# Two modulated transformer blocks with differential, latent, indexed and causal attention

A Trainium2 kernel in Tile, and a series of changes to it. Each change is traced through the code, then its result is given.

The kernel streams weights in pieces through `raw` tiles (7 slots) on the sync DMA queue, splits each one that a `Group` uses into a high and a low F32R part on ScalarE and VectorE, and multiplies them with equally split activations on TensorE. `Group.mm` accumulates each group in two PSUM tiles of tag "ps", with tokens on partitions in mode "B" and weight columns on partitions in mode "A". `ModPiece` forms modulation vectors outside TensorE: a product with `s_row` and a sum over the free dimension, done by GpSimd with ScalarE or by VectorE alone. Attention and much of the rope, transposes and normalisation run as generators in `bg`, advanced by `bg.step()` between the matmuls. Tile derives the semaphores from the accesses in code order, and gives out slots per tag.

## The inputs

The reference program's inputs, by name, type and shape:

~~~text
x: float32 [1, 256, 2048]
c: float32 [1, 2048]
positions: int32 [1, 256]
w_ada: float32 [1, 2048, 12288]
b_ada: float32 [1, 12288]
g_norm_mix: float32 [1, 2048]
w_in: float32 [1, 2048, 3904]
lambda_q1: float32 [1, 64]
lambda_k1: float32 [1, 64]
lambda_q2: float32 [1, 64]
lambda_k2: float32 [1, 64]
g_diff_sub: float32 [1, 128]
g_q_a: float32 [1, 512]
w_q_b: float32 [1, 512, 1536]
g_kv_a: float32 [1, 256]
w_kv_b: float32 [1, 256, 2048]
w_out: float32 [1, 2048, 2048]
g_norm_ffn: float32 [1, 2048]
w_ff1: float32 [1, 2048, 8192]
w_ff2: float32 [1, 8192, 2048]
g_final: float32 [2048]
c_2: float32 [1, 2048]
w_ada_2: float32 [1, 2048, 12288]
b_ada_2: float32 [1, 12288]
g_pre_mix_2: float32 [1, 2048]
g_post_mix_2: float32 [1, 2048]
w_in_2: float32 [1, 2048, 11344]
w_moba_out_2: float32 [1, 1024, 2048]
w_dsa_out_2: float32 [1, 1024, 2048]
w_o_2: float32 [1, 2048, 2048]
g_pre_ffn_2: float32 [1, 2048]
g_post_ffn_2: float32 [1, 2048]
w_ff1_2: float32 [1, 2048, 8192]
w_ff2_2: float32 [1, 8192, 2048]
~~~

## The kernel

This version passes the check below. Parts that the changes do not touch are left out, as marked.

~~~python
from collections import defaultdict
from contextlib import ExitStack
import numpy as np
import concourse.bass as bass
import concourse.tile as tile
from concourse import mybir
from concourse._compat import with_exitstack
F32 = mybir.dt.float32
F32R = mybir.dt.float32r
I32 = mybir.dt.int32
AF = mybir.ActivationFunctionType
ALU = mybir.AluOpType
AX = mybir.AxisListType
P = 128
D = 2048
T = 256
FF = 8192
CW = 512
EPS = 1e-6
NEG = -1.0e30
TAKEN = -3.0e38
LAMBDA_INIT = 0.8 - 0.6
N_BIG = 13
N_SMALL = 11
N_RAW = 7
N_SPLIT = 4
EDGE = 2
WARM = (16, 24, 48, 6)
MLA_ORDER = (("q", 0), ("q", 1), ("kv", 0), ("kv", 1), ("q", 2), ("kv", 2), ("q", 3), ("kv", 3))
N_HALF = 1
N_FAR = 2
LEAD = (4, 100)
N_LAG = 1
N_NEAR = 3
COL_WAIT = 4
GATE_WAIT = 4
POOL_OF = (0, 1, 3, 4, 6)
N_SLACK = 0
POOL_START = (0, 2, 4)
HELD = (8, 8, 10, 12, 12, 14)
REST = ("q_lat", "kv_lat", "dv0", "dq1", "dk1", "dv1")
DIFF = (4, 0, 1, 2, 1, 2, 3, 5, 8, 9, 12, 13, 14, 18, 19, 20)
MLA = (3, 0, 1, 2, 4, 7, 8, 10, 11, 12)
CAUSAL = (4, 0, 1, 2, 3, 6, 7, 10, 11, 12)
PLACE = (4, 10, 16, 24, 24, 0)
def _constants():
    f = np.float32
    pieces, where, at = [], {}, 0
    def put(name, v):
        nonlocal at
        v = np.ascontiguousarray(v.reshape(P, -1).astype(f))
        where[name] = (at, v.shape[1])
        at += v.shape[1]
        pieces.append(v)
    put("ident", np.eye(P))
    row = np.arange(P)
    causal = np.where(row[None, :] <= row[:, None], 0.0, NEG)
    put("mask", np.concatenate([causal, np.zeros((P, P)), causal], axis=1))
    def inv(dim, theta):
        return (f(1.0) / (f(theta) ** (np.arange(0, dim, 2, dtype=f) / f(dim)))).astype(f)
    put("inv_d", np.tile(inv(16, 500000.0), (P, 1)))
    put("inv_m", np.tile(inv(64, 10000.0), (P, 1)))
# ... lines 63 to 73 left out
CONST, CONST_AT = _constants()
VECTORS = (
# ... lines 76 to 80 left out
VECTOR_AT = {name: (b, sum(n for _, n in block[:i]))
             for b, block in enumerate(VECTORS) for i, (name, _) in enumerate(block)}
LAMBDAS = ("lambda_q1", "lambda_k1", "lambda_q2", "lambda_k2")
def _vectors(inputs):
    out = []
    for block in VECTORS:
        rows = [inputs[name].reshape(n, P) for name, n in block]
        rows.append(np.zeros((P - sum(n for _, n in block), P), np.float32))
        out += rows
    out += [np.concatenate([inputs[name].reshape(-1) for name in LAMBDAS]).reshape(2, P)]
    return np.concatenate(out, axis=0)
CUTS = {
    "w_in": [CW] * 7 + [320], "w_q_b": [384] * 4, "w_in_2": [CW] * 14 + [80] + [CW] * 8,
}
BY_COLUMN = ("w_ada", "w_ada_2")
def cut(name, w):
    rows, cols = w.shape
    out, c = [], 0
    if name in BY_COLUMN:
        return w.reshape(2, rows // 2, cols // P, P).transpose(2, 0, 3, 1).reshape(-1)
    for n in CUTS.get(name, [CW] * (cols // CW)):
        out.append(w[:, c:c + n].reshape(rows // 256, 2, P, n).transpose(0, 2, 1, 3).reshape(-1))
        c += n
    assert c == cols
    return np.concatenate(out)
class Cut:
    def __init__(self, ap, rows):
        self.ap, self.rows = ap, rows
# ... lines 109 to 111 left out
    def columns(self, col, half):
        n = self.rows // 4
        at = self.rows * col + half * 2 * n * P
        return bass.AP(tensor=self.ap.tensor, offset=self.ap.offset + at, ap=[[2 * n, P], [n, 2], [1, n]])
class Task:
    def __init__(self, gen):
        self.gen = gen
        self.at = 0
        self.done = False
    def run(self, now):
        try:
            self.at = now + (next(self.gen) or 1)
        except StopIteration:
            self.done = True
class Background:
    def __init__(self):
        self.near, self.far = [], []
        self.now = 0
# ... lines 130 to 143 left out
    def add_near(self, gen):
        t = Task(gen)
        self.near.append(t)
        return t
    def add_far(self, gen):
        t = Task(gen)
        self.far.append(t)
        return t
# ... lines 152 to 160 left out
def tile_two_blocks(ctx: ExitStack, tc: tile.TileContext, a, const_in, out):
    nc = tc.nc
    consts = ctx.enter_context(tc.tile_pool(name="consts", bufs=1))
    sb = ctx.enter_context(tc.tile_pool(name="sb", bufs=1))
    psum = ctx.enter_context(tc.tile_pool(name="psum", bufs=1, space=bass.MemoryType.PSUM))
    ctx.enter_context(tc.manual_schedule())
    bg = Background()
    def big(name, shape, dt=F32):
        return sb.tile([P] + shape, dt, name=name, tag="big", bufs=N_BIG)
    def small(name, shape, dt=F32):
        return sb.tile([P] + shape, dt, name=name, tag="small", bufs=N_SMALL)
    def tiny(name, n, dt=F32):
        return sb.tile([P, n], dt, name=name, tag="tiny", bufs=24)
    def ps_mm(name):
        return psum.tile([P, CW], F32, name=name, tag="ps", bufs=8)
    def ps_sc(name):
        return psum.tile([P, CW], F32, name=name, tag="ps", bufs=8)
    def ps_tr(name):
        return psum.tile([P, CW], F32, name=name, tag="ps", bufs=8)
    cst = consts.tile([P, CONST.shape[1]], F32, name="cst")
# ... lines 181 to 194 left out
    s_row = consts.tile([P, D], F32, name="s_row")
    vec_col = consts.tile([P, 3, P], F32, name="vec_col")
# ... lines 197 to 206 left out
    s_col = consts.tile([P, 2, 16], F32, name="s_col")
# ... lines 208 to 223 left out
    lam = consts.tile([P, 1], F32, name="lam")
    g_sub = consts.tile([P, 1], F32, name="g_sub")
    rope_d = consts.tile([P, 2, 3, 8], F32, name="rope_d")
    rope_m = consts.tile([P, 2, 3, 32], F32, name="rope_m")
    cols = {(b, m, w): consts.tile([P, 16], F32, name=f"col{b}{m}{w}")
            for b in range(2) for m in range(2) for w in ("shift", "gain")}
    pos = consts.tile([P, 2], F32, name="pos")
    pos_i = consts.tile([2, P], I32, name="pos_i")
# ... lines 232 to 248 left out
    def columns():
        turn_rows(1)
        turn_rows(2)
        yield from square_x()
        nc.vector.tensor_scalar(g_sub, vec("g_diff_sub", 0, 1), 1.0 - LAMBDA_INIT, None, op0=ALU.mult)
        pos_f = small("pos_f", [P])
        nc.scalar.activation(pos_f[:2], pos_i, AF.Copy)
        s = tiny("ssx", 2)
        nc.vector.reduce_sum(s, ss_x, axis=AX.X)
        yield
        chain = inv_rms_steps(s, 2, D)
        while True:
            try:
                next(chain)
                next(chain)
            except StopIteration as e:
                r = e.value
                break
            yield
        S["h"] = StartActs(r)
        S["h"].turn(0)
        yield
        p3 = ps_tr("pos_t")
        nc.tensor.transpose(p3[:, :2], pos_f[:2], ident[:2, :2])
        nc.vector.tensor_copy(pos, p3[:, :2])
# ... lines 274 to 365 left out
    def square_sum(src, dst):
        junk = small("junk", [src.free_size() if hasattr(src, "free_size") else src.shape[-1]])
        nc.scalar.activation(junk, src, AF.Square, accum_out=dst)
    def rope(dst, src, name, t, heads, half):
        cos, sin = tables(name, t)
        full = [P, heads, 2, half]
        r1 = small("r1", [heads, 2, half])
        r2 = small("r2", [heads, 2, half])
        nc.vector.tensor_mul(r1, src, cos[:, None, None, :].to_broadcast(full))
        for s in range(2):
            nc.vector.tensor_mul(r2[:, :, s], src[:, :, 1 - s],
                                 sin[:, s][:, None, :].to_broadcast([P, heads, half]))
        nc.vector.tensor_add(dst, r1, r2)
# ... lines 379 to 393 left out
        def __init__(self, name, nk, made=None):
            self.name, self.tiles, self.made = name, [None] * (-(-nk // 4)), made
# ... lines 396 to 408 left out
    class NormActs(Acts):
        def __init__(self, name, src, rstd, gain, shift):
            super().__init__(name, 16)
            self.src, self.rstd, self.gain, self.shift = src, rstd, gain, shift
            self.done = [0, 0]
            self.r = {}
            self.scaled = {}
        def prepare(self, t):
            if t not in self.r:
# ... lines 418 to 420 left out
                yield
        def scale(self, j, t):
            if j > 3 or (j, t) in self.scaled:
                return
            xs = self.scaled[j, t] = small("xs", [CW])
            nc.vector.tensor_scalar(xs, self.src[t][:, j * CW:(j + 1) * CW], self.r[t], None, op0=ALU.mult)
        def chunk(self, j, t):
# ... lines 428 to 434 left out
            yield
            k, sl = 4 * j, slice(t * P, (t + 1) * P)
            yield from split_scaled(ps, self.hi(k, 4)[:, :, sl], self.lo(k, 4)[:, :, sl],
                                    self.gain[:, k:k + 4], self.shift[:, k:k + 4])
# ... lines 439 to 448 left out
        def upto(self, j, t):
            while self.done[t] <= min(3, j):
                self.done[t] += 1
                finished(self.chunk(self.done[t] - 1, t))
# ... lines 453 to 457 left out
    class StartActs(Acts):
        def __init__(self, r):
            super().__init__("h1", 16)
            self.r, self.ps, self.ready = r, {}, 0
        def turn(self, e):
            xs = small("xs", [2, T])
            for t in range(2):
                nc.vector.tensor_scalar(xs[:, t], x[t][:, e * T:(e + 1) * T], self.r[:, t:t + 1], None, op0=ALU.mult)
            ps = self.ps[e] = ps_tr("h_t")
            for kk in range(2):
                for t in range(2):
                    nc.tensor.transpose(ps[:, kk * T + t * P:kk * T + (t + 1) * P],
                                        xs[:, t, kk * P:(kk + 1) * P], ident)
        def modulate(self, e):
            for kind in ("shift", "gain"):
# ... lines 473 to 476 left out
            for i in range(2):
                nc.scalar.activation(tmp[:, i], ps[:, i * T:(i + 1) * T], AF.Identity,
                                     bias=cols[0, 0, "shift"][:, k + i:k + i + 1],
                                     scale=cols[0, 0, "gain"][:, k + i:k + i + 1])
            yield
            nc.vector.tensor_copy(self.hi(k, 2), tmp)
# ... lines 483 to 489 left out
    class Group:
        def __init__(self, name, w, row, nk, col, n, acts, post=None, pre=None, mode="B", post_t=None,
                     head=False, tail=None, ks=None):
            self.k0, self.k1 = ks or (0, nk)
            self.name, self.w, self.row, self.nk, self.col, self.n = name, w, row, nk, col, n
            self.acts, self.post, self.pre, self.mode, self.post_t = acts, post, pre, mode, post_t
            self.head, self.tail = head, tail
        def begin(self):
            if self.pre is not None:
                self.pre()
            self.x = self.acts()
            self.ps = [ps_mm(f"{self.name}_{i}") for i in range(2)]
        def mm(self, k, wh, wl, ts):
            for t in ts:
                self.x.need(k, t)
            xh, xl = self.x.hi(k), self.x.lo(k)
            s, e = k == self.k0, k == self.k1 - 1
            mm = nc.tensor.matmul
            if self.mode == "B":
                for t in ts:
                    o = self.ps[t][:, :self.n]
                    xht = xh[:, t * P:(t + 1) * P]
                    mm(o, xht, wh, start=s, stop=False)
                    mm(o, xht, wl, start=False, stop=False)
                    mm(o, xl[:, t * P:(t + 1) * P], wh, start=False, stop=e)
                return
            t0, t1 = ts[0] * P, (ts[-1] + 1) * P
            s, e = s and ts[0] == 0, e and ts[-1] == 1
            nc_, w0 = (-(-self.n // P), P) if self.mode == "A" else (2, self.n // 2)
            for c in range(nc_):
                sl = slice(c * w0, min(c * w0 + P, self.n))
                o = self.ps[c // 2][:sl.stop - sl.start, (c % 2) * T + t0:(c % 2) * T + t1]
                mm(o, wh[:, sl], xh[:, t0:t1], start=s and c % 2 == 0, stop=False)
                mm(o, wh[:, sl], xl[:, t0:t1], start=False, stop=False)
                mm(o, wl[:, sl], xh[:, t0:t1], start=False, stop=e and (c % 2 == 1 or c == nc_ - 1))
            if self.mode == "C":
                rest = w0 - P
                whr = wh.rearrange("p (a c) -> p a c", a=2)[:, :, P:]
                wlr = wl.rearrange("p (a c) -> p a c", a=2)[:, :, P:]
                for t in range(2):
                    o = self.ps[1][:, t * 2 * rest:(t + 1) * 2 * rest].rearrange("p (a c) -> p a c", a=2)
                    xht = xh[:, t * P:(t + 1) * P]
                    mm(o, xht, whr, start=s and t == 0, stop=False)
                    mm(o, xht, wlr, start=False, stop=False)
                    mm(o, xl[:, t * P:(t + 1) * P], whr, start=False, stop=e and t == 1)
    def keep_warm(n):
        if n:
            ps = ps_mm("warm")
            for _ in range(n):
                nc.tensor.matmul(ps[:, :P], ident, ident, start=True, stop=True)
    class Piece:
        room = 1
        def __init__(self, g, k0, nk):
            self.g, self.k0, self.nk = g, k0, nk
            r = g.row + k0 * P
            self.src = g.w.piece(r, nk, g.col, g.n)
            self.n = g.n
            self.lo = None
        def process(self):
            self.hi = sb.tile([P, self.nk, self.n], F32R, name="wh", tag="wh", bufs=N_SPLIT + 1)
            nc.scalar.activation(self.hi, self.raw, AF.Copy)
        def finish(self):
            self.lo = sb.tile([P, self.nk, self.n], F32R, name="wl", tag="wl", bufs=N_SPLIT)
            nc.vector.tensor_sub(self.lo, self.raw, self.hi)
            del self.raw
    def consume(pieces):
        g = pieces[0].g
        if pieces[0].k0 == g.k0 and not g.head:
            g.begin()
        last = pieces[-1].k0 + pieces[-1].nk == g.k1
        if len(pieces) == 1:
            p = pieces[0]
            for i in range(p.nk):
                g.mm(p.k0 + i, p.hi[:, i], p.lo[:, i], (0, 1))
                bg.step()
            if last and g.post_t is not None:
                for t in range(2):
                    finished(g.post_t(g.ps[t], t))
        else:
            for t in range(2):
                for p in pieces:
                    for i in range(p.nk):
                        g.mm(p.k0 + i, p.hi[:, i], p.lo[:, i], (t,))
                        if i % 2:
                            bg.step()
                if last and g.post_t is not None:
                    if t == 0 or "next" not in S:
                        finished(g.post_t(g.ps[t], t))
                    else:
# ... lines 579 to 586 left out
    def wait_steps(n=4):
        if n:
            yield n
# ... lines 590 to 593 left out
    class Modulation:
        def __init__(self, blk, sec, j, nb=4):
            self.blk, self.sec, self.j, self.nb = blk, sec, j, nb
            self.w = a["w_ada" if blk == 0 else "w_ada_2"]
            self.kind = ("shift", "gain", "gate")[sec % 3]
            self.auto = True
            self.pieces = [ModPiece(self, k) for k in range(0, 4 * nb, 2)]
            self.done = False
        def column(self, src):
            blk, m, nb = self.blk, self.sec // 3, self.nb
# ... lines 604 to 606 left out
            if self.kind == "gain":
                g = (("g_norm_mix", "g_norm_ffn"), ("g_pre_mix_2", "g_pre_ffn_2"))[blk][m]
                nc.vector.scalar_tensor_tensor(dst, dst, 1.0, vec(g, c, nb), op0=ALU.add, op1=ALU.mult)
            elif self.kind == "gate" and blk == 1:
                nc.vector.tensor_mul(dst, dst, vec(("g_post_mix_2", "g_post_ffn_2")[m], c, nb))
        def finish(self):
            blk, m, j, acc = self.blk, self.sec // 3, self.j, self.acc
            yield from wait_steps(COL_WAIT)
            both = tiny("acc4", self.nb)
            nc.vector.tensor_add(both, acc[:, :self.nb], acc[:, self.nb:])
            yield
            self.column(both)
            if self.kind == "gate":
                yield GATE_WAIT
                ps = ps_tr("gate_ps")
                for i in range(4):
                    nc.tensor.transpose(ps[:, i * P:(i + 1) * P], both[:, i:i + 1].to_broadcast([P, P]), ident)
                yield 2
                if (blk, m) not in gates:
                    gates[blk, m] = big(f"gate{blk}{m}", [D])
                nc.scalar.activation(gates[blk, m][:, j * CW:(j + 1) * CW], ps, AF.Copy)
            del self.acc
            self.done = True
    class ModPiece:
        n, nk, room = CW, 2, 1
        def __init__(self, mod, k0):
            self.mod, self.k0 = mod, k0
            self.at = k0 // 4, k0 // 2 % 2
            self.pool = k0 // 2 in POOL_OF
            self.src = mod.w.columns(mod.sec * D + (mod.j * mod.nb + self.at[0]) * P, self.at[1])
        def process(self):
            mod, (i, half) = self.mod, self.at
            if self.k0 == 0:
                mod.acc = tiny("acc8", 2 * mod.nb)
            raw = self.raw.rearrange("p a b -> p (a b)")
            row = s_row[:, half * D // 2:(half + 1) * D // 2]
            dst = mod.acc[:, mod.nb * half + i:mod.nb * half + i + 1]
            if self.pool:
                nc.gpsimd.tensor_mul(raw, raw, row)
                nc.scalar.activation(raw, raw, AF.Copy, accum_out=dst)
            else:
                nc.vector.scalar_tensor_tensor(raw, raw, 1.0, row, op0=ALU.mult, op1=ALU.mult, accum_out=dst)
            del self.raw
            if self.k0 == 4 * mod.nb - 2 and mod.auto:
                bg.add_near(mod.finish())
    class Call:
        room = 0
        def __init__(self, load, process):
            self.load, self.process = load, process
    def load(p):
        if isinstance(p, Call):
            p.load()
            return
        p.raw = sb.tile([P, 2, CW], F32, name="raw", tag="raw", bufs=N_RAW)[:, :p.nk, :p.n]
        nc.sync.dma_start(p.raw, p.src)
    gates = {}
    S = {}
    def to_heads(src, dst, h0, t, n=4):
        ps = ps_tr("hd_t")
        for i in range(n):
            nc.tensor.transpose(ps[:, i * P:(i + 1) * P], src[:, i * P:(i + 1) * P], ident)
        yield
        nc.scalar.activation(dst[:, h0:h0 + n, t * P:(t + 1) * P],
                             ps[:, :n * P].rearrange("p (h q) -> p h q", h=n), AF.Copy)
    def neg_max(src, dst, scale):
        m = tiny("mx", dst.shape[-1])
        nc.vector.reduce_max(m, src, axis=AX.X)
        nc.vector.tensor_scalar(dst, m, -scale, None, op0=ALU.mult)
    def attn_causal(heads, qT, kT, v, msk, acts, scale):
        msk = msk()
        st = {}
        tiles = ((0, slice(0, P)), (1, slice(P, 3 * P)))
        def scores(h):
            ps = st[h, "ps"] = ps_sc("s")
            nc.tensor.matmul(ps[:, 0:P], qT[:, h, 0:P], kT[:, h, 0:P], start=True, stop=False)
            nc.tensor.matmul(ps[:, P:3 * P], qT[:, h, P:T], kT[:, h, :], start=False, stop=True)
        def top(h):
            s = st[h, "e"] = small("s", [3 * P])
# ... lines 685 to 687 left out
            for t, sl in tiles:
                nc.vector.reduce_max(mx[:, t:t + 1], s[:, sl], axis=AX.X)
            nc.vector.tensor_scalar(nm, mx, -scale, None, op0=ALU.mult)
        def expo(h):
            s, nm = st[h, "e"], st.pop((h, "nm"))
            sm = st[h, "sm"] = tiny("sm", 2)
            for t, sl in tiles:
                nc.scalar.activation(s[:, sl], s[:, sl], AF.Exp, bias=nm[:, t:t + 1], scale=scale,
                                     accum_out=sm[:, t:t + 1])
        def norm(h):
# ... lines 698 to 701 left out
        def turn(h):
            s = st.pop((h, "e"))
            ps = st[h, "ps"] = ps_tr("p_t")
            for i in range(3):
                nc.tensor.transpose(ps[:, i * P:(i + 1) * P], s[:, i * P:(i + 1) * P], ident)
        def copy(h):
            pT = st[h, "pT"] = small("pT", [3 * P])
            nc.scalar.activation(pT, st.pop((h, "ps"))[:, :3 * P], AF.Copy)
        def values(h):
            pT = st.pop((h, "pT"))
            ps = st[h, "ps"] = ps_sc("o")
            nc.tensor.matmul(ps[:, 0:T], v[:, 0, h * P:(h + 1) * P], pT[:, 0:T], start=True, stop=False)
            nc.tensor.matmul(ps[:, P:T], v[:, 1, h * P:(h + 1) * P], pT[:, T:3 * P], start=False, stop=True)
        yield from pipeline(heads, CAUSAL[0], list(zip(CAUSAL[1:], (
            scores, top, expo, norm, turn, copy, values, *split_parts(st, acts)))))
# ... lines 717 to 723 left out
    def pipeline(items, period, parts, ready=lambda item: True):
# ... lines 725 to 737 left out
        yield
    def softmax_parts(st, scale):
        def top(i):
            nm = st[i, "nm"] = tiny("nm", 2)
# ... lines 742 to 750 left out
    def turn_parts(st):
# ... lines 752 to 761 left out
        return turn, copy
    def attn_mla(qn, kn, kr, v, acts):
        scale = 192.0 ** -0.5
        st = {}
# ... lines 766 to 857 left out
    def copy_values(v, j):
        def post(ps, held=None):
            for t in range(2):
                put(v()[:, t, j * CW:(j + 1) * CW], ps[t], held, t)
        return post
# ... lines 863 to 867 left out
    def lazily(name, shape):
        def get():
            if name not in S:
                S[name] = big(name, shape)
            return S[name]
        return get
    order = []
    mods = []
    def add(*groups):
        lists = [pieces_of(g) for g in groups]
        if len(lists) > 1:
            while any(lists):
                for l in lists:
                    for _ in range(2):
                        order.append([l.pop(0)])
            return
        l, g = lists[0], groups[0]
        if g.head and g.mode == "B":
            order.append([l.pop(0) for _ in range(EDGE)])
        edge = EDGE if g.tail is not None else 0
        order.extend([p] for p in l[:len(l) - edge])
        if edge:
            order.append(l[len(l) - edge:])
# ... lines 891 to 893 left out
    ss_x = consts.tile([P, 2, 4], F32, name="ss_x")
# ... lines 895 to 902 left out
    start_mods = {}
    def get(name):
        return lambda: S[name]
    def lat_post(name, dim, gname):
        def post(ps, held):
            for t in range(2):
                nc.vector.tensor_add(ps[t][:, :held.shape[2]], ps[t][:, :held.shape[2]], held[:, t])
            s = tiny("sl", 2)
            for t in range(2):
                square_sum(ps[t][:, :dim], s[:, t:t + 1])
            r = inv_rms(s, 2, dim)
            xs = []
            for t in range(2):
                l = small("lat", [dim])
                nc.scalar.activation(l, ps[t][:, :dim], AF.Copy, scale=r[:, t:t + 1])
                xs.append(l)
            if name == "ckv":
                kr = small("kr", [2, 192])
                nc.vector.memset(kr, 0.0)
                for t in range(2):
                    rope(kr[:, t, 64:128].rearrange("p (h s d) -> p h s d", h=1, s=2),
                         ps[t][:, 256:320].rearrange("p (h s d) -> p h s d", h=1, s=2), "m", t, 1, 32)
            else:
                kr = None
            def later():
                yield from wait_steps()
                nk = dim // P
                acts = S[name] = Acts(name, nk)
                for k2 in range(0, nk, 2):
                    pst = ps_tr("lat_t")
                    for kk in range(2):
                        for t in range(2):
                            nc.tensor.transpose(pst[:, kk * T + t * P:kk * T + (t + 1) * P],
                                                xs[t][:, (k2 + kk) * P:(k2 + kk + 1) * P], ident)
                    yield
                    finished(split_scaled(pst, acts.hi(k2, 2), acts.lo(k2, 2), vec(gname, k2, 2), None))
                    yield
                if kr is not None:
                    S["mla_kr"] = small("mla_kr", [2, T])
                    pst = ps_tr("kr_t")
                    for i, lo in enumerate((64, 0)):
                        for t in range(2):
                            nc.tensor.transpose(pst[:, i * T + t * P:i * T + (t + 1) * P],
                                                kr[:, t, lo:lo + P], ident)
                    yield
                    nc.scalar.activation(S["mla_kr"].rearrange("p a b -> p (a b)"), pst, AF.Copy)
                    yield
            S["t_" + name] = bg.add_near(later())
# ... lines 951 to 953 left out
        def post(ps, held=None):
            src = []
            for t in range(2):
                q = small("dq", [CW])
                put(q, ps[t], held, t)
                src.append(q)
            def later():
                yield 1
                for t in range(2):
                    v = src[t].rearrange("p (h d) -> p h d", d=64)[:, :, 0:16].rearrange("p h (s d) -> p h s d", s=2)
                    rope(v, v, "d", t, 8, 8)
                yield from wait_steps()
                for t in range(2):
                    yield from to_heads(src[t], dst(), 4 * j, t)
                    yield
            S["t_" + name] = bg.add_near(later())
        return post
    def q_b_post(i):
        qn = lazily("mla_qn", [8, T])
        def post(ps):
            nc.scalar.activation(qn()[:, 2 * i:2 * i + 2].rearrange("p a b -> p (a b)"), ps[0], AF.Copy)
            qr = small("qr", [2, P])
            for t in range(2):
                rope(qr[:, t].rearrange("p (h s d) -> p h s d", h=2, s=2),
                     ps[1][:, t * P:(t + 1) * P].rearrange("p (h s d) -> p h s d", h=2, s=2), "m", t, 2, 32)
            def later():
                yield from wait_steps()
                pst = ps_tr("qr_t")
                for t in range(2):
                    nc.tensor.transpose(pst[:, t * P:(t + 1) * P], qr[:, t], ident)
                yield
                if i % 2 == 0:
                    S["mla_qr", i // 2] = small("mla_qr", [2, T])
                nc.scalar.activation(S["mla_qr", i // 2][:, i % 2], pst[:, :T], AF.Copy)
                yield
            S["t_qb", i] = bg.add_near(later())
            if i == 0:
                acts = acts_of("o_mla", 8)()
                def run():
                    while ("kvb", 0) not in S:
                        yield
                    yield from wait_for(S["t_qb", 0], S["t_ckv"])
                    yield from attn_mla(S["mla_qn"], S["mla_kn"], S["mla_kr"], S["mla_v"], acts)
                    for n in ("mla_qn", "mla_kn", "mla_v", "mla_kr", ("mla_qr", 0), ("mla_qr", 1)):
                        del S[n]
                S["t_mla"] = bg.add_far(run())
# ... lines 1000 to 1002 left out
        def post(ps):
            nc.scalar.activation(kn()[:, 2 * i:2 * i + 2].rearrange("p a b -> p (a b)"), ps[0], AF.Copy)
            nc.scalar.activation(v()[:, :, i * T:(i + 1) * T],
                                 ps[1].rearrange("p (t c) -> p t c", t=2), AF.Copy)
            S["kvb", i] = True
        return post
    def acts_of(name, nk):
        def get():
            if name not in S:
                S[name] = Acts(name, nk, set())
            return S[name]
        return get
    def wait_for(*tasks):
        while not all(t.done for t in tasks):
            yield
    def diff_half(half):
        waits = (S["t_dq"], S["t_dk"])
        def run():
            yield from wait_for(*waits)
            yield from attn_diff(half, S["dq"], S["dk"], S["dv"], acts_of("o_diff", 8)())
        S["t_diff"] = bg.add_far(run())
    def dv_post(j):
        base = copy_values(lazily("dv", [2, 8 * P]), j)
        def post(ps, held=None):
            base(ps, held)
            diff_half(j)
# ... lines 1029 to 1114 left out
    def feed_forward(blk, begin, before_last, finish):
        w1, w2 = (a[n + ("_2" if blk else "")] for n in ("w_ff1", "w_ff2"))
        def ff1_post(q, g):
            def post(ps):
                f = S["f"]
                for b in range(2):
                    k = 4 * g + 2 * b
                    r = small("relu", [2, T])
                    sq = small("sq", [2, T])
                    nc.scalar.activation(r.rearrange("p a b -> p (a b)"), ps[b], AF.Relu)
                    nc.scalar.activation(f.hi(k, 2), r, AF.Square)
                    nc.vector.tensor_mul(sq, r, r)
                    nc.vector.tensor_sub(f.lo(k, 2), sq, f.hi(k, 2))
# ... lines 1128 to 1139 left out
        def ff1_pre(q):
            def pre():
                if q == 0:
                    begin()
                S["f"] = Acts("f", 16)
            return pre
        def ff2_pre(q, j):
            def pre():
                if q == 0 and j == 0:
                    S["y"] = [big(f"y{t}", [D]) for t in range(2)]
# ... lines 1150 to 1154 left out
        for q in range(4):
            for g in range(4):
                add(Group("ff1", w1, 0, 16, (4 * q + g) * CW, CW, get("h"), ff1_post(q, g),
                          ff1_pre(q) if g == 0 else None, "A", head=q == 0 and g == 0))
            for j in range(4):
                add(Group("ff2", w2, q * D, 16, j * CW, CW, get("f"), None, ff2_pre(q, j),
                          post_t=ff2_post(q, j), tail=(WARM[1], 0)[blk] if q == 3 and j == 3 else None))
    def begin_ff1():
        for n in ("o_mla", "o_diff", "o_all", "dq", "dk", "dv"):
# ... lines 1164 to 1166 left out
    ss_g = consts.tile([P, 2, 4], F32, name="ss_g")
    def before_last_1(j):
        S["gf", j] = row_chunk("gfin", a["g_final"], j)
        def run():
            for t in range(2):
                xc = x[t][:, j * CW:(j + 1) * CW]
                yc = S["y"][t][:, j * CW:(j + 1) * CW]
                nc.vector.tensor_mul(yc, yc, gates[0, 1][:, j * CW:(j + 1) * CW])
                yield
                nc.vector.tensor_add(xc, xc, yc)
                yield
        S["t_res"] = bg.add_near(run())
    def finish_1(ps, j, t):
        bg.drain(S["t_res"])
        xc = x[t][:, j * CW:(j + 1) * CW]
        yc = S["y"][t][:, j * CW:(j + 1) * CW]
# ... lines 1183 to 1189 left out
        sum_x(j, t)
        if j == 3 and t == 0:
            S["next"] = NormActs("h3", S["y"], rstd_2(S["y"]), cols[1, 0, "gain"], cols[1, 0, "shift"])
        yield
    def rstd_2(y):
        def steps(t):
# ... lines 1196 to 1205 left out
            def later():
                r = yield from inv_rms_steps(s[:, 0:1], 1, D)
                for j in range(4):
                    yield
                    nc.vector.tensor_scalar(x[t][:, j * CW:(j + 1) * CW], y[t][:, j * CW:(j + 1) * CW], r, None,
                                            op0=ALU.mult)
            bg.add_near(later())
            return r2
        return steps
    feed_forward(0, begin_ff1, before_last_1, finish_1)
    n_blk1 = mark()
    w_in2 = a["w_in_2"]
    def begin_2():
        del S["y"], S["f"]
        gates.pop((0, 1))
        S["h"] = S.pop("next")
    def roped(name, j, table, heads, half):
        dst = lazily(name, [8, T])
        def post(ps):
            src = []
            for t in range(2):
                q = small("rq", [CW])
                rope(q.rearrange("p (h s d) -> p h s d", h=heads, s=2),
                     ps[t].rearrange("p (h s d) -> p h s d", h=heads, s=2), table, t, heads, half)
                src.append(q)
            def later():
                yield from wait_steps()
                for t in range(2):
                    yield from to_heads(src[t], dst(), 4 * j, t)
                    yield
            S["t_" + name] = bg.add_near(later())
        return post
    w_idx = consts.tile([P, 2, 16], F32, name="w_idx")
    def idx_post(ps):
        cols_t = small("ki_c", [T])
        nc.scalar.activation(cols_t[:80], ps[0][:80, :T], AF.Copy)
        def later():
            yield
            pst = ps_tr("ki_r")
            for t in range(2):
                nc.tensor.transpose(pst[:, t * 80:(t + 1) * 80], cols_t[:80, t * P:(t + 1) * P], ident[:80, :80])
            kr = small("ki", [2, 192])
            nc.vector.memset(kr, 0.0)
            yield
            for t in range(2):
                src = pst[:, t * 80:(t + 1) * 80]
                rope(kr[:, t, 64:128].rearrange("p (h s d) -> p h s d", h=1, s=2),
                     src[:, 0:64].rearrange("p (h s d) -> p h s d", h=1, s=2), "64", t, 1, 32)
                nc.scalar.activation(w_idx[:, t], src[:, 64:80], AF.Copy, scale=1.0 / 32.0)
            yield from wait_steps()
            pst = ps_tr("ki_t")
            for i, lo in enumerate((64, 0)):
                for t in range(2):
                    nc.tensor.transpose(pst[:, i * T + t * P:i * T + (t + 1) * P], kr[:, t, lo:lo + P], ident)
            yield
            S["k_idx"] = small("k_idx", [2, T])
            nc.scalar.activation(S["k_idx"].rearrange("p a b -> p (a b)"), pst, AF.Copy)
            yield
        waits = (S["t_qi"], bg.add_near(later()))
        def run():
            yield from wait_for(*waits)
            yield from index()
        S["t_index"] = bg.add_far(run())
    def index():
        qi, k_idx = S.pop("qi"), S.pop("k_idx")
        score = S["score"] = small("score", [3 * P])
        rel = {}
        def dots(h):
            ps = ps_sc("ix")
            ki = k_idx[:, h % 2]
            nc.tensor.matmul(ps[:, 0:P], qi[:, h // 2, 0:P], ki[:, 0:P], start=True, stop=False)
            nc.tensor.matmul(ps[:, P:3 * P], qi[:, h // 2, P:T], ki, start=False, stop=True)
            rel[h] = ps
        def rectify(h):
            r = small("rel", [3 * P])
            nc.scalar.activation(r, rel[h][:, :3 * P], AF.Relu)
            rel[h] = r
        def weigh(h):
            r = rel.pop(h)
            for t, sl in ((0, slice(0, P)), (1, slice(P, 3 * P))):
                w = w_idx[:, t, h:h + 1]
                if h == 0:
                    nc.vector.tensor_scalar(score[:, sl], r[:, sl], w, None, op0=ALU.mult)
                else:
                    nc.vector.scalar_tensor_tensor(score[:, sl], r[:, sl], w, score[:, sl],
                                                   op0=ALU.mult, op1=ALU.add)
        yield from pipeline(range(16), 2, ((0, dots), (1, rectify), (3, weigh)))
        nc.vector.tensor_add(score, score, mask)
        for i in range(8):
            for sl in (slice(0, P), slice(P, 3 * P)):
                m8 = tiny("m8", 8)
                nc.vector.max(m8, score[:, sl])
                nc.vector.match_replace(score[:, sl], m8, score[:, sl], TAKEN)
            yield
        nc.vector.tensor_scalar(score, score, TAKEN, None, op0=ALU.is_equal)
        nc.vector.tensor_scalar(score, score, -1.0, -NEG, op0=ALU.add, op1=ALU.mult)
        nc.vector.tensor_tensor(score, score, mask, op=ALU.min)
        yield
    for j in range(2):
        add(Group("qi", w_in2, 0, 16, 6144 + j * CW, CW, get("h"), roped("qi", j, "64", 8, 32),
                  begin_2 if j == 0 else None, head=j == 0))
    add(Group("ki", w_in2, 0, 16, 7168, 80, get("h"), idx_post, mode="A"))
    def causal_half(pre, j):
        base = copy_values(lazily(pre + "v", [2, 8 * P]), j)
        def post(ps):
            base(ps)
            waits = [S["t_" + pre + "q"], S["t_" + pre + "k"]]
            if pre == "dsa":
                waits.append(S["t_index"])
            def run():
                yield from wait_for(*waits)
                q, k, v = (S[pre + c] for c in "qkv")
                yield from attn_causal(range(4 * j, 4 * j + 4), q, k, v,
                                       lambda: S["score"] if pre == "dsa" else mask,
                                       acts_of("o_" + pre, 8)(), P ** -0.5)
            S["t_" + pre] = bg.add_far(run())
        return post
    for pre, c0 in (("dsa", 3072), ("moba", 0)):
        for j in range(2):
            for part in range(2):
                add(Group(pre + "qk"[part], w_in2, 0, 16, c0 + 1024 * part + j * CW, CW, get("h"),
                          roped(pre + "qk"[part], j, "128", 4, 64)))
            add(Group(pre + "v", w_in2, 0, 16, c0 + 2048 + j * CW, CW, get("h"), causal_half(pre, j),
                      (lambda: bg.drain(S["t_dsa"])) if pre == "moba" and j == 0 else None))
    n_qkv = mark()
    def gate_post(ps):
        S["ge"] = []
        for t in range(2):
            e = small("ge", [CW])
            nc.scalar.activation(e, ps[t], AF.Exp, scale=-1.0)
            S["ge"].append(e)
        ge = S["ge"]
        def later():
            for t in range(2):
                nc.vector.tensor_scalar(ge[t], ge[t], 1.0, None, op0=ALU.add)
                for h in range(2):
                    sl = slice(h * T, (h + 1) * T)
                    nc.vector.reciprocal(ge[t][:, sl], ge[t][:, sl])
                    yield
        S["t_ge"] = bg.add_near(later())
    def gated(pre, j):
        def post(ps):
            bg.drain(S["t_ge"])
            ge = S.pop("ge")
            for t in range(2):
                yc = S["y"][t][:, j * CW:(j + 1) * CW]
                if pre == "dsa":
                    nc.vector.tensor_mul(yc, ps[t], ge[t])
                else:
                    nc.vector.tensor_mul(ge[t], ps[t], ge[t])
                    nc.vector.tensor_add(yc, yc, ge[t])
            if pre == "moba":
                y = S["y"]
                def later():
                    yield from wait_steps(3 if j < 3 else 0)
                    acts = S["yT"]
                    for k2 in range(2):
                        pst = ps_tr("y_t")
                        for kk in range(2):
                            for t in range(2):
                                c = j * CW + (2 * k2 + kk) * P
                                nc.tensor.transpose(pst[:, kk * T + t * P:kk * T + (t + 1) * P],
                                                    y[t][:, c:c + P], ident)
                        k = 4 * j + 2 * k2
                        src = pst.rearrange("p (a b) -> p a b", a=2)
                        yield
                        nc.scalar.activation(acts.hi(k, 2), src, AF.Copy)
                        yield
                        nc.vector.tensor_sub(acts.lo(k, 2), src, acts.hi(k, 2))
                if j == 0:
                    S["yT"] = Acts("yT", 16)
                S["t_y", j] = bg.add_near(later())
        return post
    def begin_y(pre):
        def pre_f():
            bg.drain(S["t_" + pre])
            if pre == "dsa":
                bg.drain(S["t_moba"])
                for p in ("dsa", "moba"):
                    for c in "qkv":
                        S.pop(p + c)
                S.pop("score")
                S["y"] = [big(f"ya{t}", [D]) for t in range(2)]
        return pre_f
    for pre, c0, w in (("dsa", 9296, "w_dsa_out_2"), ("moba", 7248, "w_moba_out_2")):
        for j in range(4):
            add(Group("gate", w_in2, 0, 16, c0 + j * CW, CW, get("h"), gate_post))
            add(Group("o_" + pre, a[w], 0, 8, j * CW, CW, get("o_" + pre), gated(pre, j),
                      begin_y(pre) if j == 0 else None))
    n_gates = mark()
    ss_y = consts.tile([P, 2, 4], F32, name="ss_y")
# ... lines 1397 to 1514 left out
_INS = [
# ... lines 1516 to 1518 left out
def kernel(**inputs):
# ... lines 1520 to 1523 left out
    for name in _INS:
# ... lines 1525 to 1529 left out
        ap = nc.dram_tensor(f"in_{name}", v.shape, mybir.dt.from_np(v.dtype), kind="ExternalInput").ap()
        args[name] = Cut(ap, rows) if rows else ap
    arrays["vectors"] = _vectors(inputs)
    args["vectors"] = nc.dram_tensor("vectors", arrays["vectors"].shape, F32, kind="ExternalInput").ap()
    arrays["constants"] = CONST
    const_in = nc.dram_tensor("constants", CONST.shape, F32, kind="ExternalInput").ap()
    out = nc.dram_tensor("out", (1, T, D), F32, kind="ExternalOutput").ap()
# ... lines 1537 to 1541 left out
~~~

## The check

Each version is built for the chip and then run in the instruction-level simulator with its race detector on. The run must end, and the outputs must be finite and agree with the reference within bounds. A version can fail by a data race (a PSUM bank conflict among them), a semaphore race, a deadlock, NaN or inf, wrong values, a read of memory that it has not written, or a refusal by the build. The simulator fills memory that was never written with NaN and refuses most reads of bytes that still belong to an earlier tile. Tile gives a tile its slot at its first write; tiles of one tag take their slots in the order in which the code first writes them, while other ready work may be reordered; a deadlock over slots is found when the kernel is built.

## Change 1, to the kernel above

This one passes the check and is taken as given; a later change starts from it.

~~~diff
--- before.py
+++ after.py
@@ -34,7 +34,7 @@
 N_NEAR = 3
 COL_WAIT = 4
 GATE_WAIT = 4
-POOL_OF = (0, 1, 3, 4, 6)
+POOL_OF = (4, 2)
 N_SLACK = 0
 POOL_START = (0, 2, 4)
 HELD = (8, 8, 10, 12, 12, 14)
@@ -632,7 +632,7 @@
         def __init__(self, mod, k0):
             self.mod, self.k0 = mod, k0
             self.at = k0 // 4, k0 // 2 % 2
-            self.pool = k0 // 2 in POOL_OF
+            self.pool = k0 % POOL_OF[0] == POOL_OF[1]
             self.src = mod.w.columns(mod.sec * D + (mod.j * mod.nb + self.at[0]) * P, self.at[1])
         def process(self):
             mod, (i, half) = self.mod, self.at
@@ -1237,21 +1237,13 @@
         return post
     w_idx = consts.tile([P, 2, 16], F32, name="w_idx")
     def idx_post(ps):
-        cols_t = small("ki_c", [T])
-        nc.scalar.activation(cols_t[:80], ps[0][:80, :T], AF.Copy)
+        kr = small("ki", [2, 192])
+        nc.vector.memset(kr, 0.0)
+        for t in range(2):
+            rope(kr[:, t, 64:128].rearrange("p (h s d) -> p h s d", h=1, s=2),
+                 ps[t][:, 0:64].rearrange("p (h s d) -> p h s d", h=1, s=2), "64", t, 1, 32)
+            nc.scalar.activation(w_idx[:, t], ps[t][:, 64:80], AF.Copy, scale=1.0 / 32.0)
         def later():
-            yield
-            pst = ps_tr("ki_r")
-            for t in range(2):
-                nc.tensor.transpose(pst[:, t * 80:(t + 1) * 80], cols_t[:80, t * P:(t + 1) * P], ident[:80, :80])
-            kr = small("ki", [2, 192])
-            nc.vector.memset(kr, 0.0)
-            yield
-            for t in range(2):
-                src = pst[:, t * 80:(t + 1) * 80]
-                rope(kr[:, t, 64:128].rearrange("p (h s d) -> p h s d", h=1, s=2),
-                     src[:, 0:64].rearrange("p (h s d) -> p h s d", h=1, s=2), "64", t, 1, 32)
-                nc.scalar.activation(w_idx[:, t], src[:, 64:80], AF.Copy, scale=1.0 / 32.0)
             yield from wait_steps()
             pst = ps_tr("ki_t")
             for i, lo in enumerate((64, 0)):
@@ -1265,7 +1257,7 @@
         def run():
             yield from wait_for(*waits)
             yield from index()
-        S["t_index"] = bg.add_far(run())
+        bg.add_far(run())
     def index():
         qi, k_idx = S.pop("qi"), S.pop("k_idx")
         score = S["score"] = small("score", [3 * P])
@@ -1304,14 +1296,12 @@
     for j in range(2):
         add(Group("qi", w_in2, 0, 16, 6144 + j * CW, CW, get("h"), roped("qi", j, "64", 8, 32),
                   begin_2 if j == 0 else None, head=j == 0))
-    add(Group("ki", w_in2, 0, 16, 7168, 80, get("h"), idx_post, mode="A"))
+    add(Group("ki", w_in2, 0, 16, 7168, 80, get("h"), idx_post))
     def causal_half(pre, j):
         base = copy_values(lazily(pre + "v", [2, 8 * P]), j)
         def post(ps):
             base(ps)
-            waits = [S["t_" + pre + "q"], S["t_" + pre + "k"]]
-            if pre == "dsa":
-                waits.append(S["t_index"])
+            waits = (S["t_" + pre + "q"], S["t_" + pre + "k"])
             def run():
                 yield from wait_for(*waits)
                 q, k, v = (S[pre + c] for c in "qkv")
~~~

## Change 2, on top of change 1

~~~diff
--- before.py
+++ after.py
@@ -515,13 +515,13 @@
                 return
             t0, t1 = ts[0] * P, (ts[-1] + 1) * P
             s, e = s and ts[0] == 0, e and ts[-1] == 1
-            nc_, w0 = (-(-self.n // P), P) if self.mode == "A" else (2, self.n // 2)
+            nc_, w0 = (4, P) if self.mode == "A" else (2, self.n // 2)
             for c in range(nc_):
-                sl = slice(c * w0, min(c * w0 + P, self.n))
-                o = self.ps[c // 2][:sl.stop - sl.start, (c % 2) * T + t0:(c % 2) * T + t1]
-                mm(o, wh[:, sl], xh[:, t0:t1], start=s and c % 2 == 0, stop=False)
-                mm(o, wh[:, sl], xl[:, t0:t1], start=False, stop=False)
-                mm(o, wl[:, sl], xh[:, t0:t1], start=False, stop=e and (c % 2 == 1 or c == nc_ - 1))
+                o = self.ps[c // 2][:, (c % 2) * T + t0:(c % 2) * T + t1]
+                whc = wh[:, c * w0:c * w0 + P]
+                mm(o, whc, xh[:, t0:t1], start=s and c % 2 == 0, stop=False)
+                mm(o, whc, xl[:, t0:t1], start=False, stop=False)
+                mm(o, wl[:, c * w0:c * w0 + P], xh[:, t0:t1], start=False, stop=e and c % 2 == 1)
             if self.mode == "C":
                 rest = w0 - P
                 whr = wh.rearrange("p (a c) -> p a c", a=2)[:, :, P:]
~~~

The change fixes mode `"A"` in `Group.mm` at four chunks of `P` columns and removes the clipping of weight slices and output partitions to `self.n`. Two things are to be checked: whether every remaining mode `"A"` group has `n` equal to `4 * P`, and whether the `start` and `stop` flags still open and close each tile of `self.ps` exactly once.

The printed mode "A" groups are the `ff1` groups, whose `n` is `CW`, 512 or four times `P`. The widths that `CUTS` allows besides 512 are 320, 384 and 80. The 320 columns go to `lat_post`, which reads `ps[t][:, 256:320]`, the mode "B" layout; the 384 go to `q_b_post`, which reads `ps[1]` by token tile as mode "C" writes it; `ki` is built in mode "B". At 512 the last slice ends at 3 * 128 + 128 = 512, so the clip never cut anything. In mode "C" `w0` is 192 or 256, and `w0 + P` is 320 of 384 or 384 of 512, again inside `n`.

In mode "A" `start` is set at chunks 0 and 2 for the first `k`, once per tile of `self.ps`. As the Trainium skill's page "PSUM — Partial Sum Buffer" says, that clears the written bits of the whole bank, so the odd chunk's first matmul overwrites. `stop` now needs `c % 2 == 1`; the dropped case `c == nc_ - 1` named chunk 3 or chunk 1, both odd. The emitted matmuls are those of the version it starts from.

Verdict: it passes the check.

Result: the version passed the check.

## Change 3, to the kernel above

~~~diff
--- before.py
+++ after.py
@@ -1304,7 +1304,7 @@
     for j in range(2):
         add(Group("qi", w_in2, 0, 16, 6144 + j * CW, CW, get("h"), roped("qi", j, "64", 8, 32),
                   begin_2 if j == 0 else None, head=j == 0))
-    add(Group("ki", w_in2, 0, 16, 7168, 80, get("h"), idx_post, mode="A"))
+    add(Group("ki", w_in2, 0, 16, 7168, 80, get("h"), idx_post))
     def causal_half(pre, j):
         base = copy_values(lazily(pre + "v", [2, 8 * P]), j)
         def post(ps):
~~~

The change builds the `ki` group in the default mode `"B"` instead of mode `"A"`, and leaves `idx_post` as it was. Two things are to be checked: whether `ps[0][:80, :T]` holds the 80 columns on partitions and both token tiles along the free dimension, and whether every element that `idx_post` copies into `cols_t` was written by the group's matmuls.

In mode "B", `Group.mm` writes `o = self.ps[t][:, :self.n]` with `xht`, 128 tokens, as the stationary operand and `wh`, 80 columns wide, as the moving one. Tokens therefore lie on partitions and the 80 weight columns along the free dimension, and token tile 1 goes to `ps[1]`. `idx_post` is written for the other layout: it takes `ps[0][:80, :T]` as 80 columns on partitions and 256 tokens in the free dimension. That is one fault.

The group's matmuls write free columns 0 to 79 of `ps[0]`. The copy `nc.scalar.activation(cols_t[:80], ps[0][:80, :T], AF.Copy)` reads columns 0 to 255, so 176 columns of each of 80 partitions were never written in this tile. Tag "ps" has 8 slots that all earlier groups and transposes have used, and those columns still hold an earlier tile's bytes.

This copy is the first reader of `ps[0]`, so the read is refused there, before the wrong layout could show as values. On a chip it would take stale bytes into `k_idx`.

Verdict: it reads memory that it has not written, or goes out of bounds.

Result: the version read memory that it had not written, or went out of bounds.

~~~text
RuntimeError: Attempt to read data for psum tensor ki_0_12184 (id: 254) accessed memory that's potentially conflicting with
  - h_t_11906 (line 179, id: 248)
~~~

## Change 4, to the kernel above

~~~diff
--- before.py
+++ after.py
@@ -34,7 +34,7 @@
 N_NEAR = 3
 COL_WAIT = 4
 GATE_WAIT = 4
-POOL_OF = (0, 1, 3, 4, 6)
+POOL_OF = (4, 2)
 N_SLACK = 0
 POOL_START = (0, 2, 4)
 HELD = (8, 8, 10, 12, 12, 14)
@@ -632,7 +632,7 @@
         def __init__(self, mod, k0):
             self.mod, self.k0 = mod, k0
             self.at = k0 // 4, k0 // 2 % 2
-            self.pool = k0 // 2 in POOL_OF
+            self.pool = k0 % POOL_OF[0] == POOL_OF[1]
             self.src = mod.w.columns(mod.sec * D + (mod.j * mod.nb + self.at[0]) * P, self.at[1])
         def process(self):
             mod, (i, half) = self.mod, self.at
~~~

The change sets `POOL_OF` to `(4, 2)` and has `ModPiece` use it as a modulus and remainder of `k0`, so in a full `Modulation` the GpSimd path takes the pieces with `half` equal to 1. Two things are to be checked: whether every column of `mod.acc` is written before `Modulation.finish` adds its halves, and whether every other use of `POOL_OF` accepts the new meaning.

A full `Modulation` has `nb` of 4 and pieces `k0` = 0, 2, ..., 14, with `self.at = k0 // 4, k0 // 2 % 2`. `k0 % 4 == 2` picks 2, 6, 10 and 14, where `half` is 1. Column `mod.nb * half + i` gives 4 to 7 to the GpSimd path and 0 to 3 to `scalar_tensor_tensor`: eight pieces, eight columns, each once. One branch multiplies `raw` by `row` on GpSimd and sums with a ScalarE copy's `accum_out`; the other does both on VectorE, so the sums agree. `mod.acc` is made before the branch, and `finish` is still added by piece 14 at the end of `process`. Its `tensor_add` reads both halves after those writes in code order, and Tile makes it wait for both writing engines.

In the printed code `POOL_OF` is read only in `ModPiece.__init__`, in the line that the diff rewrites with the value; `POOL_OF[0]` is 4 and `POOL_OF[1]` is 2, and `self.pool` stays a boolean for `if self.pool`. `POOL_START` is a tuple of its own. The `raw` tile is dropped at the same `del self.raw` after either branch.

Verdict: it passes the check.

Result: the version passed the check.

## Change 5, on top of change 2

~~~diff
--- before.py
+++ after.py
@@ -632,7 +632,7 @@
         def __init__(self, mod, k0):
             self.mod, self.k0 = mod, k0
             self.at = k0 // 4, k0 // 2 % 2
-            self.pool = k0 % POOL_OF[0] == POOL_OF[1]
+            self.pool = k0 // 2 in POOL_OF
             self.src = mod.w.columns(mod.sec * D + (mod.j * mod.nb + self.at[0]) * P, self.at[1])
         def process(self):
             mod, (i, half) = self.mod, self.at
~~~

The change selects GpSimd pieces by `k0 // 2 in POOL_OF` again while `POOL_OF` stays `(4, 2)`, so in a full `Modulation` only `k0` of 4 and 8 take that path. Two things are to be checked: whether both branches of `ModPiece.process` write the same sum to `dst`, and whether `raw` slots are released in time for later `load` calls under the new engine split.

With `POOL_OF` at `(4, 2)`, `k0 // 2 in POOL_OF` holds for `k0` of 4 and 8, both with `half` 0, so columns 1 and 2 of `mod.acc` come from the GpSimd path. Pieces 2, 6, 10 and 14 move to VectorE. On the first path `nc.gpsimd.tensor_mul(raw, raw, row)` forms the products and the ScalarE copy sums them into `dst`; on the second, `scalar_tensor_tensor` forms `raw * 1.0 * row` and sums it into the same `dst`. `row` and `dst` are computed above the branch from `half` and `i`, so column and sum do not depend on the engine, apart from rounding.

`load` gives `raw` one of 7 slots and fills it on the sync queue without looking at `pool`, so the first writes keep their order. In either branch the last reader stands just before `del self.raw`, at the same place in the code. Those readers need this piece's own DMA, `s_row` and the slot of `mod.acc`, as before the change; the engine differs, but the order of the code does not. A load waiting for the slot therefore waits for work that does not wait for it.

Verdict: it passes the check.

Result: the version passed the check.
